# A change to a kernel

A Trainium2 kernel in raw Bass. Each change is traced through the code before it is run; then its result is given, and at the end why.

## The inputs

From the reference program:

~~~python
D_MODEL = 2048
BATCH = 1
SEQ = 256
DEPTH = 1
D_MIX = D_MODEL
D_POOL = D_MIX // 4
D_HYENA = 3 * D_MIX // 8
D_GMLP = D_MIX - D_POOL - D_HYENA
POOL_WINDOWS = (2, 4, 8, 16)
N_POOL_GROUPS = len(POOL_WINDOWS)
POOL_GROUP_DIM = D_POOL // N_POOL_GROUPS
HYENA_GROUP_DIM = 128
N_HYENA_GROUPS = D_HYENA // HYENA_GROUP_DIM
FILTER_BANDS = 16
FILTER_EMB = 1 + 2 * FILTER_BANDS
FILTER_HIDDEN = 64
DECAY_TARGET = 1e-2
FAST_DECAY_PCT = 0.3
SLOW_DECAY_PCT = 1.5
CHUNK = 128
GMLP_HEAD_DIM = 128
N_GMLP_HEADS = D_GMLP // GMLP_HEAD_DIM
D_IN_PROJ = D_POOL + 3 * D_HYENA + 2 * D_GMLP
D_FF = 5632
CONV_WIDTH = 3
RMS_EPS = 1e-6
LN_EPS = 1e-5
CHUNK_2 = 64
N_MEM = 256
NORM_EPS = 1e-6
NEG_INF = -1e30
A_HEADS = 8
A_HEAD_DIM = 128
A_WIDTH = A_HEADS * A_HEAD_DIM
A_LEFT_CHUNKS = 8
A_BAND = (A_LEFT_CHUNKS + 1) * CHUNK_2
REL_CLIP = 128
B_HEADS = 16
B_HEAD_DIM = 64
B_WIDTH = B_HEADS * B_HEAD_DIM
DECAY_LORA = 64
ICLR_LORA = 64
GN_EPS = 64e-5
C_HEADS = 4
C_HEAD_DIM = 256
def setup_inputs(seed=0):
    out = dict(first_inputs(seed))
    for name, value in second_inputs(seed + 1).items():
        if name != "x":
            out[name + "_2"] = value
    return out
def setup_inputs(seed=0):
    import zlib
    import numpy as np
    out = dict(_drawn_inputs(seed))
    spreads = {}
    factors = {'pool_b': 5.084,
     'hy_short_b': 6.621,
     'hy_filt_freq1': 8.0,
     'hy_filt_freq2': 8.0,
     'gm_ln_g': 2.891,
     'gm_ln_b': 7.042,
     'ffn_conv_b': 4.235,
     'a_q_g_2': 8.0,
     'a_k_g_2': 8.0,
     'b_mu_w_2': 64.0,
     'b_k_k_2': 64.0,
     'b_k_a_2': 12.271,
     'b_ln_b_2': 22.113,
     'mem_norm_g_2': 8.0,
     'c_q_g_2': 8.0,
     'c_k_g_2': 8.0,
     'a_rel_bias_2': 8.0,
     'b_w2_2': 5.691,
     'b_ln_w_2': 4.678}
    for name, (base, spread) in spreads.items():
        noise = np.random.default_rng([zlib.crc32(name.encode()), seed]).standard_normal(out[name].shape)
        drawn = base * np.exp(spread * noise) if base else spread * noise
        out[name] = jnp.asarray(drawn.astype(out[name].dtype))
    for name, factor in factors.items():
        out[name] = (out[name] * factor).astype(out[name].dtype)
    return out
~~~

## The kernel

This version passes the check below. Parts that the changes do not touch are left out, as marked.

~~~python
from contextlib import ExitStack, contextmanager
from itertools import count
import numpy as np
import concourse.bass as bass
from concourse import mybir
ALU = mybir.AluOpType
ACT = mybir.ActivationFunctionType
F32 = mybir.dt.float32
F32R = mybir.dt.float32r
AX_X = mybir.AxisListType.X
P = 128
T = 256
D = 2048
KT = D // P
HY = 6
D_HY = HY * P
# ... lines 17 to 20 left out
HEADS_A = 8
HEADS_C = 4
SUB = 8
NEG = -1e30
TWO_PI = 2.0 * np.pi
ROUND = float(1.5 * 2 ** 23)
PI_HI = 6.28125
PI_LO = float(np.float32(TWO_PI - PI_HI))
PI_CUT = 3.1415925
RING = 4
UK = 4
UN = 256
U_IN = 17 * 4
U_OUT = 8 * 4
U_UP = FF_HALF * 4
U_DOWN = 4 * 11
U_LORA = 4
U_RA = HEADS_A * 16
U_MEM = 8 * 4
U_C = HEADS_C * 8
U_MERGE = 8 * 18
UNITS = U_IN + U_OUT + 2 * (U_UP + U_DOWN) + U_LORA + U_RA + U_MEM + U_C + U_MERGE + U_OUT
PARAMS = [("norm_mix", 16), ("pool_b", 4), ("pool_scale", 4), ("hy_w", 54), ("hy_b", 18), ("hy_skip", 6),
          ("gm_g", 6), ("gm_b", 6), ("norm_ffn", 16), ("ffn", 8 * FF_TILES), ("norm_final", 16),
          ("norm_g", 16), ("mem_g", 16), ("rwkv", 80), ("mu_wa", 1), ("w0", 8), ("a0", 8), ("aq_g", 1),
          ("ak_g", 1), ("cq_g", 2), ("ck_g", 2), ("f_b1", 1), ("f_fr1", 1), ("f_b2", 1), ("f_fr2", 1)]
COL = {}
_at = 0
for _name, _n in PARAMS:
    COL[_name] = _at
    _at += _n
NPAR = _at
# ... lines 53 to 62 left out
def const_tables():
# ... lines 64 to 68 left out
    block = (rh // SUB) == (ch // SUB)
    parts = {
        "ident": eye, "upper": rh < ch, "upper_in": block & (rh < ch), "lower_in": block & (rh > ch),
        "lower_out": (rh > ch) & ~block, "ident64": rh == ch, "upper_eq": rh <= ch,
# ... lines 73 to 75 left out
    return np.concatenate([parts[n].astype(np.float32) for n, _ in CONSTS], axis=1)
def hyena_tables():
# ... lines 78 to 82 left out
    freqs = np.concatenate([np.arange(P), np.arange(T - 1, P - 1, -1)])
    times = np.concatenate([np.arange(0, T, 2), np.arange(1, T, 2)])
    forward = [tab[:, freqs].reshape(P, 2, T) for tab in (cos, sin)]
    inverse = [(tab.T / T)[:, times].reshape(2, P, T).transpose(1, 0, 2) for tab in (cos, sin)]
# ... lines 87 to 91 left out
    feat = np.concatenate([tt, np.cos(fw), -np.sin(fw)], axis=-1).astype(f32)
    lo = np.log(1e-2)
    deltas = np.linspace(lo / 1.5, lo / 0.3, D_HY, dtype=f32)
    decay = np.exp(-(tt * np.abs(deltas)[None, :]).astype(np.float64)).astype(f32)
    decay = decay.reshape(P, 2, D_HY)
    inv = np.zeros((4, T), f32)
    for g, win in enumerate((2, 4, 8, 16)):
# ... lines 99 to 101 left out
    return tables, feat.T, decay, np.broadcast_to(inv, (P, 4, T))
# ... lines 103 to 122 left out
        before = {k: base.get(k, 0) + extra.get(k, 0) for k in keys}
# ... lines 124 to 132 left out
def build(nc, a):
    out_ap = a["out"]
    with ExitStack() as ctx:
        def sb(name, shape, dt=F32):
            return ctx.enter_context(nc.sbuf_tensor(name, shape, dt))
        def sem(name):
            return ctx.enter_context(nc.semaphore(name))
        banks = [ctx.enter_context(nc.psum_tensor(f"bank{i}", [P, 512], F32)) for i in range(8)]
        raw = [sb(f"raw{i}", [P, UK, UN]) for i in range(RING)]
        w_hi = [sb(f"w_hi{i}", [P, UK, UN], F32R) for i in range(RING)]
        w_lo = [sb(f"w_lo{i}", [P, UK, UN], F32R) for i in range(RING)]
        x = sb("x", [P, KT, T])
        par = sb("par", [P, NPAR])
# ... lines 146 to 154 left out
        def place(name, shape, at, dt=F32):
            size = 4 * int(np.prod(shape[1:]))
            assert at + size <= usable, (name, at + size, usable)
            placed[name] = at + size
            return nc.alloc_sbuf_tensor_at(name, shape, dt, offset=arena_at + at)
        K = 1024
# ... lines 161 to 169 left out
        ln_root = place("ln_root", [P, T], 16 * K)
        z1 = place("z1", [P, HY, T], 38 * K)
        zv = place("zv", [P, HY, T], 44 * K)
        k_re = place("k_re", [P, 2, D_HY], 50 * K)
        k_im = place("k_im", [P, 2, D_HY], 56 * K)
        dft = place("dft", [P, 4, 2, T], 62 * K)
        decay = place("decay", [P, 2, D_HY], 70 * K)
        f_fwd = place("f_fwd", [P, 2, D_HY], 76 * K)
        f_bwd = place("f_bwd", [P, 2, D_HY], 82 * K)
        f_sum = place("f_sum", [P, 2, D_HY], 88 * K)
        feat = place("feat", [33, T], 94 * K)
        fw1 = place("fw1", [33, 64], 95 * K)
        fw2 = place("fw2", [64, 64], 95 * K + 256)
        fh = [place(f"fh{i}", [64, T], (96 + i) * K) for i in range(4)]
        fw3 = place("fw3", [64, 2 * D_HY], 16 * K)
        gv = place("gv", [P, HY, T], 70 * K)
        gu = place("gu", [P, HY, T], 76 * K)
        gsq = place("gsq", [P, HY, T], 82 * K)
        gvt = place("gvt", [P, 2, D_HY], 82 * K)
        zt = place("zt", [P, 2, D_HY], 88 * K)
        ws = place("ws", [P, HY, P], 94 * K)
        pw = place("pw", [P, 4, P], 97 * K)
        bs = place("bs", [P, HY, P], 99 * K)
        prod = [place(f"prod{i}", [P, 384], (38 + 6) * K + 1536 * i) for i in range(4)]
        mix = place("mix", [P, 2, T], 44 * K)
        PW = 272
# ... lines 196 to 239 left out
        for n, w in (("pr", 257), ("pk", 257), ("pv", 257), ("t0", 256), ("r", 256), ("k0", 256), ("v", 256),
                     ("k2", 256), ("kk", 256), ("sqrk", 512), (None, 256), ("ep", 260), ("en", 256),
# ... lines 242 to 290 left out
        psum_for_dve = sem("psum_for_dve")
# ... lines 292 to 302 left out
        filt_in = sem("filt_in")
        tables_in = sem("tables_in")
# ... lines 305 to 332 left out
        LAST_FILTER = ((3, 4, 5, 6), (7, 2, 3, 4))
# ... lines 334 to 336 left out
        def col(name, i=0):
            return par[:, bass.ds(COL[name] + i, 1)]
# ... lines 339 to 341 left out
        def by_parity(ap2d):
            return ap2d.rearrange("p (t e) -> p e t", e=2)
        def b4(bank):
            return banks[bank][:, :].rearrange("p (c t) -> p c t", c=4)
        HALVES = (slice(0, 64), slice(64, P))
        STATE = (2, 6)
        OUT = (6, 2)
        def b64(bank):
            return banks[bank][:, 0:NCH * CHUNK].rearrange("p (c t) -> p c t", c=NCH)
        def upper64(bank):
            return banks[bank][:, T:T + NCH * CHUNK].rearrange("p (c t) -> p c t", c=NCH)
        def out_of(h):
            return banks[OUT[h]][HALVES[h], T:2 * T]
        def bcast(ap2d, n):
            return ap2d.unsqueeze(1).broadcast_to([P, n, ap2d.shape[1]])
        final_fill = {}
        block = ctx.enter_context(nc.Block())
        @block.gpsimd
        def _(pool):
            pool.wait_ge(landed[1], 16)
            for dst, src in ((feat[:, :], "feat"), (fw1[:, :], "fw1"), (fw2[:, :], "fw2")):
                pool.dma_start(dst, a[src]).then_inc(filt_in, 16)
            pool.wait_ge(landed[3], 2 * 16)
            for dst, src in ((fw3[:, :], "fw3"), (decay[:, :, :], "decay"), (dft[:, :, :, :], "dft")):
                pool.dma_start(dst, a[src]).then_inc(tables_in, 16)
            pool.wait_ge(free_early, 1)
            for dst, src in ((ws[:, :, :], "ws"), (pw[:, :, :], "pw")):
                pool.dma_start(dst, a[src]).then_inc(mixer_in, 16)
            pool.dma_start(bs[:, :, :].rearrange("p e q -> p (e q)"), a["bs"].broadcast_to([P, HY * P]))\
                .then_inc(mixer_in, 16)
            pool.wait_ge(free_inv, 1)
            pool.dma_start(inv[:, :, :], a["inv"]).then_inc(inv_in, 16)
            pool.wait_ge(free_mem, 1)
            for c in range(4):
                cs = slice(4 * c, 4 * c + 4)
# ... lines 377 to 382 left out
        @block.tensor
        def _(pe):
            n = Counts(pe)
            slots = count()
            def mm(out, lhsT, rhs, start=True, stop=True):
                return pe.matmul(out, lhsT, rhs, start=start, stop=stop, skip_group_check=True)
            def unit(bank, k0, hi, lo, first, last, tiles=2, fresh=True):
                slot = next(slots) % RING
                pe.wait_ge(split_done, n.next("split"))
                o = p2(bank)
                for kk in range(UK):
                    for t in range(tiles):
                        wh = w_hi[slot][:, kk, t * P:(t + 1) * P]
                        wl = w_lo[slot][:, kk, t * P:(t + 1) * P]
                        rh, rl = hi[:, k0 + kk, :], lo[:, k0 + kk, :]
                        mm(o[:, t, :], wh, rh, first and kk == 0 and t == 0, False)
                        mm(o[:, t, :], wh, rl, False, False)
                        m = mm(o[:, t, :], wl, rh, False, last and kk == UK - 1 and t == tiles - 1)
                m.then_inc(unit_used, 1)
            def group(bank, hi, lo, k0=0, units=4, tiles=2, filled=True, arriving=False, ready=None, then=None, after=None):
                if filled:
                    pe.wait_ge(bank_read[bank], n.now(("fill", bank)))
                n.next(("fill", bank))
                for u in range(units):
                    if arriving:
# ... lines 408 to 410 left out
                    unit(bank, k0 + UK * u, hi, lo, u == 0, u == units - 1, tiles)
# ... lines 412 to 415 left out
            def from_dve(k=1):
                pe.wait_ge(dve_for_pe, n.next("dve", k))
            def from_act(k=1):
                pe.wait_ge(act_for_pe, n.next("act", k))
            def norm_sums(*accs, k=2):
                from_dve()
                for i, src in enumerate(accs):
                    for t in range(k):
                        m = mm(banks[2][:, i * T:(i + 1) * T], con_("ones"), src[:, t, :], t == 0, t == k - 1)
                m.then_inc(psum_for_act, 1)
            def first_sums():
                pe.wait_ge(tab_in, 32)
                norm_sums(acc)
            group(0, h_hi, h_lo, filled=False, arriving=True)
            pe.wait_ge(filt_in, 3 * 16)
            mm(banks[3][0:64, 0:T], fw1[:, :], feat[:, :]).then_inc(psum_for_dve, 1)
            group(1, h_hi, h_lo, filled=False, then=(1, first_sums))
            pe.wait_ge(ones_rounded, 1)
            from_act()
            mm(banks[3][0:64, 0:T], fw2[:, :], fh[3][:, :]).then_inc(psum_for_dve, 1)
            group(0, h_hi, h_lo)
            from_act()
            pe.wait_ge(tables_in, 3 * 16)
            def filter_products(c, *qs):
                for q in qs:
                    mm(banks[LAST_FILTER[c][q]][:, 0:384], by_parity(fh[3][:, :])[:, c, :],
                       fw3[:, q * 384:(q + 1) * 384]).then_inc(psum_for_dve, 1)
            def banks_again():
                from_dve(2)
                filter_products(1, 2, 3)
            filter_products(0, 0, 1, 2, 3)
            filter_products(1, 0, 1)
            group(1, h_hi, h_lo, then=(0, banks_again))
            from_dve(6)
            from_dve()
            for tab, src in ((0, f_sum), (1, f_bwd)):
                for odd in range(2):
                    for c in range(2):
                        if tab and odd:
                            pe.wait_ge(even_kept, c + 1)
                        mm(banks[FILTER_BANKS[tab][odd][c]][:, 0:384], dft[:, tab, odd, 0:P],
                           src[:, odd, c * 384:(c + 1) * 384]).then_inc(psum_for_dve if odd else psum_for_act, 1)
            for p in range(4, 9):
                group(p % 2, h_hi, h_lo)
            group(1, h_hi, h_lo)
            from_dve()
            for c in range(2):
                for half in range(2):
                    b = 3 + 2 * c + half
                    for j in range(3):
                        m = pe.transpose(banks[b][:, j * P:(j + 1) * P], by_parity(z1[:, 3 * half + j, :])[:, c, :],
# ... lines 467 to 471 left out
            for i, (f, c) in enumerate(((0, 0), (0, 1), (1, 0), (1, 1))):
                if i >= 2:
                    from_dve()
                for part in range(2):
                    b = 3 + 2 * (i % 2) + part
                    for k in range(2):
                        m = mm(banks[b][:, 0:384], dft[:, part, k, f * P:(f + 1) * P],
                               zt[:, k, c * 384:(c + 1) * 384], k == 0, k == 1)
                m.then_inc(psum_for_dve, 1)
            group(0, h_hi, h_lo)
            from_dve(3)
            for j in range(HY):
                for odd in range(2):
                    o = banks[3 + j // 2][:, (j % 2) * T + odd * P:(j % 2) * T + (odd + 1) * P]
                    mm(o, k_re[:, odd, j * P:(j + 1) * P], dft[:, 2, 0, odd * P:(odd + 1) * P], True, False)
                    m = mm(o, k_im[:, odd, j * P:(j + 1) * P], dft[:, 3, 0, odd * P:(odd + 1) * P], False, True)
                if j % 2:
                    m.then_inc(psum_for_dve, 1)
# ... lines 490 to 492 left out
            m.then_inc(psum_for_dve, 1)
# ... lines 494 to 510 left out
            for e in range(HY):
# ... lines 512 to 514 left out
                if e % 2:
                    m.then_inc(psum_for_dve, 1)
# ... lines 517 to 519 left out
            m.then_inc(psum_for_dve, 1)
# ... lines 521 to 532 left out
            for half in range(2):
# ... lines 534 to 537 left out
                        group(b, h_hi, h_lo)
                for q in range(4):
                    pair = (1, 0) if q % 2 else (2, 3)
                    for b in pair:
                        if half or q or b != 3:
                            pe.wait_ge(bank_read[b], n.now(("fill", b)))
                        n.next(("fill", b))
                    for u in range(11):
                        slot = next(slots) % RING
                        if q == 0:
                            pe.wait_ge(hidden_ready, n.next("hidden", 2))
                        pe.wait_ge(split_done, n.next("split"))
                        wh4 = w_hi[slot][:, :, :].rearrange("p k n -> p (k n)").rearrange("p (k n) -> p k n", k=2)
                        wl4 = w_lo[slot][:, :, :].rearrange("p k n -> p (k n)").rearrange("p (k n) -> p k n", k=2)
                        for kk in range(2):
                            for t in range(4):
                                o = p2(pair[t // 2])[:, t % 2, :]
                                wh, wl = wh4[:, kk, t * P:(t + 1) * P], wl4[:, kk, t * P:(t + 1) * P]
                                rh, rl = m_hi[:, 2 * u + kk, :], m_lo[:, 2 * u + kk, :]
                                mm(o, wh, rh, u == 0 and kk == 0 and t % 2 == 0, False)
                                mm(o, wh, rl, False, False)
                                m = mm(o, wl, rh, False, u == 10 and kk == 1 and t % 2 == 1)
                        m.then_inc(unit_used, 1)
                        if half and (q, u) == (1, 9):
                            norm_sums(memacc)
            ident = con_("ident")
            def channel_sums(src, bank=7):
                for s in range(2):
                    m = mm(banks[bank][:, 0:T], con_("ones"), src[:, s, :], s == 0, s == 1)
# ... lines 567 to 602 left out
            def product(out, lhs, rhs):
                return lambda hs, c: mm(out[hs, c, :], lhs(hs, c), rhs(hs, c))
            def of(t):
                return lambda hs, c: t[hs, c, :]
            def eye(hs, c):
                return con_("ident64")[hs, :]
            def less_mean(hs, c):
                return con_("center")[hs, hs]
            def corners(*products):
                n_, last = len(products), [None] * len(products)
                for j in range(n_):
                    turns = [(j, 0), ((j + 1) % n_, 1)]
                    for c in range(NCH):
                        for i, h in (turns if j == 0 else turns[::-1]):
                            last[i] = products[i](HALVES[h], c)
                return last
            part_slot = []
            def part(k, half=None, hi=h_hi, lo=h_lo, banks_of=(0, 1, 0, 1)):
                bank = banks_of[k // 4]
                if half != 1:
                    if k % 4 == 0:
                        pe.wait_ge(bank_read[bank], n.now(("fill", bank)))
                        n.next(("fill", bank))
                    pe.wait_ge(split_done, n.next("split"))
                    part_slot.append(next(slots) % RING)
                slot = part_slot[-1]
                o = p2(bank)
                for kk in {None: range(4), 0: range(2), 1: range(2, 4)}[half]:
                    for t in range(2):
                        wh = w_hi[slot][:, kk, t * P:(t + 1) * P]
                        wl = w_lo[slot][:, kk, t * P:(t + 1) * P]
                        rh, rl = hi[:, (k % 4) * UK + kk, :], lo[:, (k % 4) * UK + kk, :]
                        mm(o[:, t, :], wh, rh, k % 4 == 0 and kk == 0 and t == 0, False)
                        mm(o[:, t, :], wh, rl, False, False)
                        m = mm(o[:, t, :], wl, rh, False, k % 4 == 3 and kk == 3 and t == 1)
                if half != 0:
                    m.then_inc(unit_used, 1)
            def two_halves(ones):
                mm(banks[7][:, :], ones[:, :], s_hi[:, :, :].rearrange("p s t -> p (s t)"), True, False)
                return mm(banks[7][:, :], ones[:, :], s_lo[:, :, :].rearrange("p s t -> p (s t)"), False, True)
            def heads(k):
                part(k)
# ... lines 645 to 651 left out
            def chain_of(w):
                def sa_of(c):
                    return SA[:, c % 2, :] if c else w["SA0"][:, 0, :]
                def state(c):
                    for h in range(2):
                        hs = HALVES[h]
                        mm(banks[STATE[h]][hs, 0:CHUNK], w["Bt"][hs, c, :], sa_of(c)[hs, :], True, False)
                    for h in range(2):
                        hs = HALVES[h]
                        t = mm(banks[STATE[h]][hs, 0:CHUNK], w["Kk"][hs, c, :], w["Vt"][hs, c, :], False, True)
                    t.then_inc(psum_for_dve, 1)
                def output(c):
                    cs = slice(c * CHUNK, (c + 1) * CHUNK)
                    for h in (1, 0):
                        hs = HALVES[h]
                        mm(out_of(h)[:, cs], sa_of(c)[hs, :], w["BKb"][hs, c, :], True, False)
                    if c:
                        for h in (1, 0):
                            hs = HALVES[h]
                            mm(out_of(h)[:, cs], S[hs, c % 2, :], w["r"][hs, c, :], False, False)
                    for h in (1, 0):
                        hs = HALVES[h]
                        t = mm(out_of(h)[:, cs], w["Vt"][hs, c, :], w["BKk"][hs, c, :], False, True)
                    return t
                def solve(c):
                    for h in range(2):
                        hs = HALVES[h]
                        t = mm(banks[STATE[h]][hs, 0:CHUNK], w["sol"][hs, c, :], S[hs, c % 2, :])
                    t.then_inc(psum_for_dve, 1)
                return state, output, solve
            def late(units, g):
# ... lines 683 to 686 left out
                a_ = lambda hs, c: small["a"][hs, c * CHUNK:(c + 1) * CHUNK]
                v_ = lambda hs, c: small["v"][hs, c * CHUNK:(c + 1) * CHUNK]
# ... lines 689 to 694 left out
                p.then_inc(psum_for_dve, 1)
                q.then_inc(psum_for_dve, 1)
                p, q = corners(product(b64(4), a_, m["b"]), product(upper64(7), v_, less_mean))
                p.then_inc(psum_for_dve, 1)
# ... lines 699 to 717 left out
                p.then_inc(psum_for_dve, 1)
# ... lines 719 to 728 left out
                p.then_inc(psum_for_dve, 1)
                q.then_inc(psum_for_act, 1)
                mm(banks[7][:, 0:P], qk[:, 0, 0:P], qk[:, 1, 0:P])
                mm(banks[7][:, P:P + T], qk[:, 0, P:T], qk[:, 1, :]).then_inc(psum_for_dve, 1)
# ... lines 733 to 739 left out
                p.then_inc(psum_for_dve, 1)
# ... lines 741 to 757 left out
                p.then_inc(psum_for_dve, 1)
                q.then_inc(psum_for_dve, 1)
# ... lines 760 to 765 left out
                p.then_inc(psum_for_dve, 1)
                q.then_inc(psum_for_act, 1)
                from_dve()
                for i, o in enumerate((0, P, 2 * P)):
# ... lines 770 to 778 left out
                p.then_inc(psum_for_dve, 1)
# ... lines 780 to 783 left out
                mm(banks[5][:, P:T], av_t[:, 1, :], prt[:, T:T + P], False, True).then_inc(psum_for_dve, 1)
# ... lines 785 to 848 left out
            def scores(h):
# ... lines 850 to 854 left out
                m.then_inc(psum_for_dve, 1)
# ... lines 856 to 864 left out
            def attended(h):
# ... lines 866 to 870 left out
                m.then_inc(psum_for_dve, 1)
# ... lines 872 to 910 left out
        @block.sync
        def _(sp):
            sp.dma_start(par[:, 0:KT], a["par"][:, 0:KT]).then_inc(gain_in, 16)
            for s in range(RING):
                sp.dma_start(raw[s][:, :, :], a["units"][s].rearrange("p (k n) -> p k n", k=UK))\
# ... lines 916 to 921 left out
            sp.dma_start(par[:, KT:NPAR], a["par"][:, KT:NPAR]).then_inc(tab_in, 16)
            at = RING
            for first, units in ((RING, FIRST_BLOCK - RING), (MEM_AT, 12), (FIRST_BLOCK, U_LORA), (MEM_AT + 12, 20),
                                 (FIRST_BLOCK + U_LORA, U_RA + U_C), (MEM_AT + U_MEM, U_MERGE + U_OUT)):
                with sp.Fori(0, units // RING) as i:
                    for s in range(RING):
                        sp.wait_ge(split_done, i * RING + (at + s - RING + 1))
                        sp.dma_start(raw[s][:, :, :],
                                     a["units"][i * RING + (first + s)].rearrange("p (k n) -> p k n", k=UK))\
# ... lines 931 to 936 left out
        @block.scalar
        def _(act):
# ... lines 939 to 944 left out
            def split():
                slot = next(slots) % RING
                u = n.next("unit")
                act.wait_ge(landed[slot], n.next(("landed", slot), 16))
                if not isinstance(u, int) or u > RING:
                    act.wait_ge(unit_used, u - RING)
                copy(w_hi[slot][:, :, :], raw[slot][:, :, :]).then_inc(hi_done, 1)
# ... lines 952 to 956 left out
            def psum(k=1):
                act.wait_ge(psum_for_act, n.next("psum", k))
            def from_dve(k=1):
                act.wait_ge(dve_for_act, n.next("dve", k))
# ... lines 961 to 964 left out
            def squares(src, sq, arrived):
                for c in range(4):
                    act.wait_ge(arrived[c], 16)
                    cs = slice(4 * c, 4 * c + 4)
                    to_dve(act.activation(sq[:, cs, :], src[:, cs, :], ACT.Square))
            def root_of_mean(dst, src):
                psum()
                to_dve(act.activation(dst, src, ACT.Sqrt, bias=con_("eps6"), scale=1.0 / D))
# ... lines 973 to 980 left out
            act.activation(spare[:, 0:1], col("norm_mix", 0), ACT.Identity)
            for c in range(4):
                split()
                for t in range(4 * c, 4 * c + 4):
# ... lines 985 to 988 left out
                    to_dve(act.activation(h_hi[:, t, :], x[:, t, :], ACT.Identity, scale=col("norm_mix", t)))
# ... lines 990 to 1004 left out
            def hyena(p):
# ... lines 1006 to 1008 left out
                for s in range(2):
                    m = act.activation(dst[:, j + s, :], rows[:, s, :], ACT.Identity,
                                       bias=col("hy_b", 2 * p + s), scale=col("hy_w", 18 + 2 * p + s))
                to_dve(m)
            def sine():
                from_dve()
                to_pe(act.activation(fh[3][:, :], fh[2][:, :], ACT.Sin))
            sine()
# ... lines 1017 to 1019 left out
            sine()
# ... lines 1021 to 1025 left out
            for tab, dst in enumerate((k_re, k_im)):
# ... lines 1027 to 1063 left out
            to_dve(act.activation(ln_root[:, :], banks[7][:, 0:T], ACT.Sqrt, bias=con_("eps5"), scale=1.0 / D_HY))
# ... lines 1065 to 1092 left out
            def centre_tap(half, tile, q, b):
# ... lines 1094 to 1096 left out
                for s in range(2):
                    m = act.activation(conv_o[:, q, s, :], scaled_up[:, q, s, :], ACT.Identity,
                                       bias=col("ffn", base + (4 * s + 3)), scale=col("ffn", base + (4 * s + 1)))
# ... lines 1100 to 1124 left out
            for half in range(2):
# ... lines 1126 to 1128 left out
                with n.loop(FF_HALF // 2 - 1, land(8) | {"unit": 8, "dve": 4, ("fill", 0): 1, ("fill", 1): 1}) as j:
                    for q, b in enumerate((0, 1)):
# ... lines 1131 to 1158 left out
            def decays(j):
                psum()
                act.activation(yall[:, 8 + j, :], banks[3 + j % 2][:, 0:T], ACT.Sigmoid, bias=col("w0", j))
                to_pe(act.activation(yall[:, j, :], banks[5 + j % 2][:, 0:T], ACT.Sigmoid, bias=col("a0", j)))
# ... lines 1163 to 1224 left out
            def keep(dst, src):
                psum()
                to_pe(copy(flat(dst), src[:, 0:NCH * CHUNK]))
            ep4 = small["ep"][:, :].rearrange("p (c t) -> p c t", c=NCH)
            def heads(k, g, par):
# ... lines 1230 to 1249 left out
                if k == 13:
# ... lines 1251 to 1255 left out
                    act.activation(decay_c[par][:, :, :], cg4[:, :, CHUNK - 1:CHUNK], ACT.Exp, scale=-rate)
# ... lines 1257 to 1268 left out
            def late(units, par, chain=True, tail=False):
                w = chains[par]
# ... lines 1271 to 1321 left out
            def squared_outputs():
                psum()
                for h in range(2):
                    act.activation(small["gsq"][HALVES[h], :], out_of(h), ACT.Square)
                for h in range(2):
                    act.activation(g_hi[HALVES[h], :], out_of(h), ACT.Square)
                copy(small["o"][HALVES[0], :], out_of(0))
                to_dve(copy(small["o"][HALVES[1], :], out_of(1)))
# ... lines 1330 to 1418 left out
        @block.vector
        def _(dve):
            n = Counts(dve)
            slots = count()
            def split():
                slot = next(slots) % RING
                dve.wait_ge(hi_done, n.next("unit"))
                dve.tensor_tensor(w_lo[slot][:, :, :], raw[slot][:, :, :], w_hi[slot][:, :, :].bitcast(F32),
# ... lines 1427 to 1432 left out
            def psum(k=1):
                dve.wait_ge(psum_for_dve, n.next("psum", k))
            def from_act(k=1):
                dve.wait_ge(act_for_dve, n.next("act", k))
            def step(ins):
                ins.then_inc(dve_step, 1)
                n.next("step")
# ... lines 1440 to 1459 left out
            def ts(out, x_, s0, s1=None, op0=ALU.mult, op1=None):
                return dve.tensor_scalar(out, x_, s0, s1, op0) if op1 is None else \
                    dve.tensor_scalar(out, x_, s0, s1, op0, op1)
# ... lines 1463 to 1473 left out
            def normalised(src, gain, f, hi, lo, rt, with_units=False, quarters=range(4)):
                def scaled(c):
                    for t in range(4 * c, 4 * c + 4):
                        m = stt(f[:, t, :], src[:, t, :], gain(t), rt[:, :], ALU.mult, ALU.mult)
# ... lines 1478 to 1491 left out
            def running(tile, first, last=False, gained=False):
# ... lines 1493 to 1498 left out
                if gained:
                    for s in range(2):
                        g2 = gains[:, 0, bass.ds(tile + s, 1)]
                        if first:
                            m = ts(acc_g[:, s, :], acc_x[:, s, :], g2)
# ... lines 1504 to 1508 left out
            for c in range(4):
                split()
                for t in range(4 * c, 4 * c + 4):
                    from_act()
                    m = stt(h_lo[:, t, :], x[:, t, :], col("norm_mix", t), h_hi[:, t, :].bitcast(F32), ALU.mult,
# ... lines 1514 to 1542 left out
            def hyena(p):
                dst = (x0, z1, zv)[p // 3]
                j = 2 * (p % 3)
                b = p % 2
                in_rows(p)
                if p == 0:
                    split()
                from_act()
                last = taps([dst[:, j + s, :] for s in range(2)], b, [col("hy_w", 2 * p + s) for s in range(2)],
                            [col("hy_w", 36 + 2 * p + s) for s in range(2)])
                step(last[0]())
                step(last[1]())
            def sine(b_, fr):
                u, k, r = fh[0][:, :], fh[1][:, :], fh[2][:, :]
                psum()
                step(ts(u, banks[3][0:64, 0:T], col(b_)[0:64, :], col(fr)[0:64, :], ALU.add, ALU.mult))
                settle()
                step(ts(k, u, float(1.0 / TWO_PI), ROUND, ALU.mult, ALU.add))
                settle()
                step(ts(k, k, ROUND, None, ALU.subtract))
                settle()
                step(stt(r, k, -PI_HI, u, ALU.mult, ALU.add))
                settle()
                step(stt(r, k, -PI_LO, r, ALU.mult, ALU.add))
                settle()
                to_act(ts(r, r, PI_CUT, -PI_CUT, ALU.min, ALU.max))
            sine("f_b1", "f_fr1")
            split()
            inverted(root)
            hyena(0)
            split4(2)
            sine("f_b2", "f_fr2")
            hyena(1)
            split4()
            hyena(2)
            dve.wait_ge(tables_in, 3 * 16)
            for c in range(2):
                for q in range(4):
                    psum()
                    dst = f_fwd if q < 2 else f_bwd
                    qs = slice((q % 2) * 384, (q % 2 + 1) * 384)
                    to_pe(tt(dst[:, c, qs], banks[LAST_FILTER[c][q]][:, 0:384], decay[:, c, qs], ALU.mult))
            settle_pe()
            dve.memset(f_bwd[0:1, 0, :], 0.0).then_inc(free_early, 1)
            dve.wait_ge(free_early, 1)
            step(tt(f_sum[:, :, :], f_fwd[:, :, :], f_bwd[:, :, :], ALU.add))
            settle()
            to_pe(tt(f_bwd[:, :, :], f_fwd[:, :, :], f_bwd[:, :, :], ALU.subtract))
            split4()
            hyena(3)
            for tab, dst in enumerate((k_re, k_im)):
# ... lines 1594 to 1608 left out
            for i, (f, c) in enumerate(((0, 0), (0, 1), (1, 0), (1, 1))):
# ... lines 1610 to 1642 left out
            for k in range(3):
                psum()
                for s in range(2):
                    step(stt(mix[:, s, :].rearrange("p (t e) -> p t e", e=2),
                             z1[:, 2 * k + s, :].rearrange("p (t e) -> p t e", e=2), col("hy_skip", 2 * k + s),
# ... lines 1648 to 1658 left out
            for j in range(HY):
                m = stt(gv[:, j, :], banks[6][:, 0:T], -1.0 / D_HY, gv[:, j, :], ALU.mult, ALU.add)
# ... lines 1661 to 1669 left out
            for j in range(HY):
                m = ts(gv[:, j, :], gv[:, j, :], col("gm_g", j), col("gm_b", j), ALU.mult, ALU.add)
# ... lines 1672 to 1686 left out
            for g in range(4):
                src = (pool_a, pool_b, pool_a, pool_b)[g]
                step(tt(pool_d[:, g, :], src[:, g, 8:8 + T], inv[:, g, :], ALU.mult))
# ... lines 1690 to 1710 left out
            for g in range(4):
                m = ts(y_part[:, g, :], banks[6 + g // 2][:, (g % 2) * T:(g % 2 + 1) * T], col("pool_b", g),
                       col("pool_scale", g), ALU.add, ALU.mult)
# ... lines 1714 to 1728 left out
            step(tt(gains[:, 0, :], par[:, COL["norm_final"]:COL["norm_final"] + KT],
                    par[:, COL["norm_final"]:COL["norm_final"] + KT], ALU.mult))
            step(tt(gains[:, 1, :], par[:, COL["norm_final"]:COL["norm_final"] + KT],
                    par[:, COL["norm_g"]:COL["norm_g"] + KT], ALU.mult))
            def gained_pair(tile, gain):
                for s in range(2):
                    one = bass.ds(tile + s, 1)
                    m = ts(scratch2[:, one, :], x[:, one, :], gain(tile + s))
# ... lines 1737 to 1741 left out
            with n.loop(4, {"unit": 8, ("fill", 0): 1, ("fill", 1): 1, "step": 4, "act": 2, "to_act": 2,
                            "to_pe": 2}) as i:
                for q, b in enumerate((1, 0)):
# ... lines 1745 to 1748 left out
                    gained_pair(tile, lambda t: col("norm_ffn", t))
# ... lines 1750 to 1756 left out
            def side_taps(half, tile, q):
# ... lines 1758 to 1760 left out
                for s in range(2):
                    step(stt(o[:, s, 1:T], u[:, s, 0:T - 1], col("ffn", base + 4 * s), o[:, s, 1:T], ALU.mult, ALU.add))
                settle()
                to_act(stt(o[:, 0, 0:T - 1], u[:, 0, 1:T], col("ffn", base + 2), o[:, 0, 0:T - 1], ALU.mult, ALU.add))
                step(stt(o[:, 1, 0:T - 1], u[:, 1, 1:T], col("ffn", base + 6), o[:, 1, 0:T - 1], ALU.mult, ALU.add))
# ... lines 1766 to 1780 left out
            def memory_low(q, u):
# ... lines 1782 to 1785 left out
                for c in range(4):
                    for i in range(2):
                        if (q, u) == MEM_SCALED[c][i]:
                            for t in (4 * c + 2 * i, 4 * c + 2 * i + 1):
                                m = stt(scratch3[:, t, :], memx[:, t, :], col("mem_g", t), memroot[:, :], ALU.mult,
# ... lines 1791 to 1796 left out
            for half in range(2):
# ... lines 1798 to 1802 left out
                with n.loop(FF_HALF // 2 - 1, {"unit": 8, "act": 6, "to_act": 4, "step": 6, ("fill", 0): 1,
                                               ("fill", 1): 1}) as j:
                    for q, b in enumerate((1, 0)):
# ... lines 1806 to 1811 left out
                for q in range(4):
# ... lines 1813 to 1818 left out
                    for s, b in enumerate(pair):
# ... lines 1820 to 1822 left out
                    for s, b in enumerate(pair):
# ... lines 1824 to 1828 left out
            def keys_scaled(g):
# ... lines 1830 to 1833 left out
                for s in range(2):
                    t = mk[:, 2 * g + s, :]
                    m = stt(t, t, col("ck_g", s), mroots[:, g, :], ALU.mult, ALU.mult)
# ... lines 1837 to 1842 left out
            step(ts(root3[:, :], banks[2][:, 0:T], 1e-6))
# ... lines 1844 to 1860 left out
            to_act(stt(lt[:, :], lt[:, :], col("mu_wa"), lx[:, 1:T + 1], ALU.mult, ALU.add))
# ... lines 1862 to 1865 left out
            def residual_normed(ts_):
                for t in ts_:
                    step(stt(x[:, t, :], x[:, t, :], col("norm_final", t), root2[:, :], ALU.mult, ALU.mult))
            a4, b4_ = (t.rearrange("p g (c t) -> p (g c) t", t=CHUNK)
                        for t in (yall[:, 8:16, :], ping[:, :, :]))
            def prefix(k):
                src, dst = ((a4, b4_), (b4_, a4))[k % 2]
                s = 1 << k
                step(tt(dst[:, :, s:CHUNK], src[:, :, s:CHUNK], src[:, :, 0:CHUNK - s], ALU.add))
                step(dve.tensor_copy(dst[:, :, 0:s], src[:, :, 0:s]))
# ... lines 1876 to 1883 left out
            def rw_of(g):
                return lambda c: col("rwkv", g * RW_COLS + c)
            def keys_of(g):
# ... lines 1887 to 1897 left out
                step(ts(sm["kk"][:, :], sm["k0"][:, :], rw(K_K)))
                step(ts(sm["t0"][:, :], icl_g, 1.0, rw(K_A), ALU.subtract, ALU.mult))
                settle()
                step(tt(sm["sq"], sm["kk"][:, :], sm["kk"][:, :], ALU.mult))
# ... lines 1902 to 1906 left out
            def heads(k, g, par):
                w = chains[par]
# ... lines 1909 to 1921 left out
                if k == 10:
                    dve.wait_ge(head_sums, n.next("sums"))
                    to_act(ts(sm["sq"], banks[7][:, 0:T], 1e-24, None, ALU.max))
                    settle()
                    tt(sm["rk"], banks[7][:, T:2 * T], sm["v"][:, :], ALU.mult).then_inc(sums_read, 1)
                if k == 11:
# ... lines 1928 to 1930 left out
                    step(tt(sm["kk"][:, :], sm["kk"][:, :], sm["sq"], ALU.mult))
# ... lines 1932 to 1934 left out
                    step(tt(sm["t0"][:, :], sm["kk"][:, :], icl_g, ALU.mult))
                if k == 13:
# ... lines 1937 to 1942 left out
                    step(stt(c4(sm["a"][:, :]), c4(sm["kk"][:, :]), -1.0, ep4[:, :, 0:CHUNK], ALU.mult, ALU.mult))
# ... lines 1944 to 1952 left out
            def chain_of(par):
                w, decay = chains[par], decay_c[par]
                def first_state():
                    psum()
                    for h, sent in ((0, step), (1, to_pe)):
                        hs = HALVES[h]
                        sent(ts(S[hs, 1, :], banks[STATE[h]][hs, 0:CHUNK], decay[hs, 0, :]))
                def solved(c):
                    settle_pe()
                    if c < NCH - 1:
                        step(ts(S_dec[:, :], S[:, c % 2, :], decay[:, c, :]))
                    psum()
                    for h, sent in ((0, step), (1, to_pe)):
                        hs = HALVES[h]
                        sent(tt(SA[hs, c % 2, :], banks[STATE[h]][hs, 0:CHUNK], w["SA0"][hs, c, :], ALU.add))
                def state(c):
                    psum()
                    settle()
                    for h, sent in ((0, step), (1, to_pe)):
                        hs = HALVES[h]
                        sent(stt(S[hs, (c + 1) % 2, :], banks[STATE[h]][hs, 0:CHUNK], decay[hs, c, :], S_dec[hs, :],
# ... lines 1974 to 1978 left out
            def normed_output(g, par):
                w = chains[par]
# ... lines 1981 to 1984 left out
                step(ts(sm["gk"][:, :], sm["gk"][:, :], rw_of(g)(LN_W), rw_of(g)(LN_B), ALU.mult, ALU.add))
# ... lines 1986 to 1991 left out
            def late(units, g, par, chain=True, prepare=None):
                w = chains[par]
                first_state, solved, state = chain_of(1 - par)
# ... lines 1995 to 2008 left out
                step(stt(qk[:, 0, :], qk[:, 0, :], col("aq_g"), qr[:, 0, :], ALU.mult, ALU.mult))
                to_pe(stt(qk[:, 1, :], qk[:, 1, :], col("ak_g"), qr[:, 1, :], ALU.mult, ALU.mult))
# ... lines 2011 to 2034 left out
                to_act(ts(stat[:, 2:4], stat[:, 0:2], -1.0))
# ... lines 2036 to 2050 left out
                step(ts(prb[:, 0:P], prb[:, 0:P], stat[:, 6:7]))
                to_pe(ts(prb[:, P:3 * P], prb[:, P:3 * P], stat[:, 7:8]))
# ... lines 2053 to 2071 left out
                if prepare:
                    for k in range(8, 13):
                        units(k)
                    if chain:
                        normed_output(g - 1, 1 - par)
# ... lines 2077 to 2079 left out
                first_state, solved, state = chain_of(par)
# ... lines 2081 to 2089 left out
                normed_output(g - 1, 1 - par)
# ... lines 2091 to 2097 left out
                normed_output(g, par)
# ... lines 2099 to 2147 left out
            def query_scaled(h):
# ... lines 2149 to 2151 left out
                for s in range(2):
                    q = cqs[:, 2 * h + s, :]
                    m = stt(q, q, col("cq_g", s), croots[:, h, :], ALU.mult, ALU.mult)
                    (step(m) if s == 0 else m.then_inc(query_normed, 1))
            def largest():
# ... lines 2157 to 2160 left out
                to_act(ts(cstat[:, 2:4], cstat[:, 0:2], -1.0 / 16))
            def softmax():
# ... lines 2163 to 2165 left out
                step(ts(cp[:, 0, :], cp[:, 0, :], cstat[:, 6:7]))
                to_pe(ts(cp[:, 1, :], cp[:, 1, :], cstat[:, 7:8]))
# ... lines 2168 to 2243 left out
            dve.wait_ge(unit_used, UNITS)
            read(tt(obuf[:, 14:16, :], x[:, 14:16, :], p2(1), ALU.add), 1)
SHAPES = {"units": (UNITS, P, UK * UN), "xT": (P, KT, T), "memT": (P, KT, T), "par": (P, NPAR),
          "con": (P, NCONST), "feat": (33, T), "fw1": (33, 64), "fw2": (64, 64), "fw3": (64, 2 * D_HY),
          "dft": (P, 4, 2, T), "decay": (P, 2, D_HY), "ws": (P, HY, P), "pw": (P, 4, P), "bs": (1, HY * P),
          "inv": (P, 4, T), "lora": (P, 1024), "bias": (HEADS_A, P, 384)}
def lay_out(v):
    def tiles(vec):
        return np.ascontiguousarray(vec.reshape(-1, P).T)
    def units(w, cols):
        w = w[:, cols].reshape(-1, UK, P, len(cols) // UN, UN)
        return w.transpose(3, 0, 2, 1, 4).reshape(-1, P, UK * UN)
    def cols_of(tile_list):
        return np.concatenate([np.arange(t * P, (t + 1) * P) for t in tile_list])
    def down(w, half):
        w = w[half * FF_HALF * P:(half + 1) * FF_HALF * P].reshape(11, 2, P, 4, 512)
        return w.transpose(3, 0, 2, 1, 4).reshape(-1, P, UK * UN)
    w_in = v["w_in"][0]
    order = list(range(4, 22)) + list(range(28, 34)) + [22, 23] + list(range(4)) + list(range(24, 28))
    parts = [units(w_in, cols_of(order)), units(v["w_out"][0], np.arange(D))]
    up = v["ffn_w_up"][0]
    for half in range(2):
        ts_ = [t for j in range(half * FF_HALF, (half + 1) * FF_HALF) for t in (j, FF_TILES + j)]
        parts += [units(up, cols_of(ts_)), down(v["ffn_w_down"][0], half)]
    w2 = v["w_in_2"][0]
    AQ, AK, AV, AZ, BR, BK_, BV, BZ = (8 * i for i in range(8))
    lora = np.zeros((D, UN), np.float32)
    lora[:, 0:P] = w2[:, 64 * P:65 * P]
    parts.append(units(lora, np.arange(UN)))
    loop = [t for g in range(8) for t in (BR + g, BK_ + g, BV + g, BZ + g, AQ + g, AK + g, AV + g, AZ + g)]
    parts.append(units(w2, cols_of(loop)))
    CQ, GA = 65, 81
    parts.append(units(w2, cols_of(range(CQ, CQ + 16))))
    parts.append(units(v["w_mem_kv_2"][0], np.arange(D)))
    ups = [v[n][0] for n in ("w_up_a_2", "w_up_b_2", "w_up_c_2")]
    for j in range(8):
        for m in range(3):
            t = GA + 16 * m + 2 * j
            parts.append(units(w2, cols_of([t, t + 1])))
            parts.append(units(ups[m], cols_of([2 * j, 2 * j + 1])))
    parts.append(units(v["w_o_2"][0], np.arange(D)))
    stream = np.concatenate(parts)
    par = np.zeros((P, NPAR), np.float32)
    def put(name, cols, at=0):
        par[:cols.shape[0], COL[name] + at:COL[name] + at + cols.shape[1]] = cols
    put("norm_mix", tiles(v["norm_mix"][0]))
    put("pool_b", tiles(v["pool_b"][0]))
    put("pool_scale", tiles(v["pool_scale"][0]))
    for k in range(3):
        put("hy_w", tiles(v["hy_short_w"][0][k]), 18 * k)
    put("hy_b", tiles(v["hy_short_b"][0]))
    put("hy_skip", tiles(v["hy_skip"][0]))
    put("gm_g", tiles(v["gm_ln_g"][0]))
# ... lines 2297 to 2299 left out
    ffn = ffn.reshape(P, 2, FF_TILES, 4).transpose(0, 2, 1, 3).reshape(P, -1)
# ... lines 2301 to 2305 left out
    rows = [mu[0], mu[1], mu[2], v["b_k_k_2"][0], v["b_k_a_2"][0], v["b_r_k_2"][0].reshape(-1), v["b_ln_w_2"][0],
            v["b_ln_b_2"][0]]
    for k, r in enumerate(rows):
        par[:, COL["rwkv"] + k:COL["rwkv"] + 80:RW_COLS] = tiles(r)
    put("mu_wa", np.concatenate([v["b_mu_w_2"][0], v["b_mu_a_2"][0]])[:, None])
# ... lines 2311 to 2314 left out
    for name, key in (("f_b1", "hy_filt_b1"), ("f_fr1", "hy_filt_freq1"), ("f_b2", "hy_filt_b2"),
                      ("f_fr2", "hy_filt_freq2")):
        put(name, v[key][0][:, None])
    dft, feat, decay, inv = hyena_tables()
    q, k = np.arange(T)[:, None], np.arange(T)[None, :]
    rel = v["a_rel_bias_2"][0][:, np.clip(q - k, -P, P) + P]
    bias = np.concatenate([rel[:, 0:P, 0:P], rel[:, P:T, :]], axis=2)
    out = {
        "units": stream,
        "xT": v["x"][0].T.reshape(KT, P, T).transpose(1, 0, 2),
        "memT": v["mem_2"][0].T.reshape(KT, P, T).transpose(1, 0, 2),
        "par": par, "con": const_tables(), "feat": feat, "fw1": v["hy_filt_w1"][0], "fw2": v["hy_filt_w2"][0],
        "fw3": v["hy_filt_w3"][0], "dft": dft, "decay": decay, "inv": inv,
        "ws": v["gm_w_s"][0].transpose(2, 0, 1), "pw": v["pool_w"][0].transpose(1, 0, 2),
        "bs": v["gm_b_s"][0].reshape(1, -1),
        "lora": np.concatenate([v["b_w2_2"][0], v["b_a2_2"][0]]),
# ... lines 2331 to 2333 left out
def kernel(**inputs):
# ... lines 2335 to 2346 left out
    return np.ascontiguousarray(y.transpose(1, 0, 2).reshape(D, T).T)[None]
~~~

## The check

Each version is built for the chip and then run in the instruction-level simulator with its race detector on. The run must end, and the outputs must be finite and agree with the reference within bounds. A version can fail by a data race, a semaphore race, a deadlock, NaN or inf, wrong values, a read of memory that it has not written, or a refusal by the build. The simulator fills memory that was never written with NaN and refuses most reads of bytes that still belong to an earlier tile.

## Change 1, to the kernel above

~~~diff
--- before.py
+++ after.py
@@ -30,6 +30,7 @@
 RING = 4
 UK = 4
 UN = 256
+LINE = 4
 U_IN = 17 * 4
 U_OUT = 8 * 4
 U_UP = FF_HALF * 4
@@ -352,6 +353,8 @@
             return banks[bank][:, T:T + NCH * CHUNK].rearrange("p (c t) -> p c t", c=NCH)
         def out_of(h):
             return banks[OUT[h]][HALVES[h], T:2 * T]
+        def columns(w, block, t):
+            return w[:, block, :].rearrange("p (l t e) -> p t l e", t=2, e=LINE)[:, t, ::-1, ::-1]
         def bcast(ap2d, n):
             return ap2d.unsqueeze(1).broadcast_to([P, n, ap2d.shape[1]])
         final_fill = {}
@@ -392,8 +395,7 @@
                 o = p2(bank)
                 for kk in range(UK):
                     for t in range(tiles):
-                        wh = w_hi[slot][:, kk, t * P:(t + 1) * P]
-                        wl = w_lo[slot][:, kk, t * P:(t + 1) * P]
+                        wh, wl = columns(w_hi[slot], kk, t), columns(w_lo[slot], kk, t)
                         rh, rl = hi[:, k0 + kk, :], lo[:, k0 + kk, :]
                         mm(o[:, t, :], wh, rh, first and kk == 0 and t == 0, False)
                         mm(o[:, t, :], wh, rl, False, False)
@@ -547,12 +549,11 @@
                         if q == 0:
                             pe.wait_ge(hidden_ready, n.next("hidden", 2))
                         pe.wait_ge(split_done, n.next("split"))
-                        wh4 = w_hi[slot][:, :, :].rearrange("p k n -> p (k n)").rearrange("p (k n) -> p k n", k=2)
-                        wl4 = w_lo[slot][:, :, :].rearrange("p k n -> p (k n)").rearrange("p (k n) -> p k n", k=2)
                         for kk in range(2):
                             for t in range(4):
                                 o = p2(pair[t // 2])[:, t % 2, :]
-                                wh, wl = wh4[:, kk, t * P:(t + 1) * P], wl4[:, kk, t * P:(t + 1) * P]
+                                block = 2 * kk + t // 2
+                                wh, wl = columns(w_hi[slot], block, t % 2), columns(w_lo[slot], block, t % 2)
                                 rh, rl = m_hi[:, 2 * u + kk, :], m_lo[:, 2 * u + kk, :]
                                 mm(o, wh, rh, u == 0 and kk == 0 and t % 2 == 0, False)
                                 mm(o, wh, rl, False, False)
@@ -629,8 +630,7 @@
                 o = p2(bank)
                 for kk in {None: range(4), 0: range(2), 1: range(2, 4)}[half]:
                     for t in range(2):
-                        wh = w_hi[slot][:, kk, t * P:(t + 1) * P]
-                        wl = w_lo[slot][:, kk, t * P:(t + 1) * P]
+                        wh, wl = columns(w_hi[slot], kk, t), columns(w_lo[slot], kk, t)
                         rh, rl = hi[:, (k % 4) * UK + kk, :], lo[:, (k % 4) * UK + kk, :]
                         mm(o[:, t, :], wh, rh, k % 4 == 0 and kk == 0 and t == 0, False)
                         mm(o[:, t, :], wh, rl, False, False)
@@ -2282,7 +2282,8 @@
             parts.append(units(w2, cols_of([t, t + 1])))
             parts.append(units(ups[m], cols_of([2 * j, 2 * j + 1])))
     parts.append(units(v["w_o_2"][0], np.arange(D)))
-    stream = np.concatenate(parts)
+    stream = np.concatenate(parts).reshape(UNITS, P, UK, 2, P // LINE, LINE)[:, :, :, :, ::-1, ::-1]
+    stream = stream.transpose(0, 1, 2, 4, 3, 5).reshape(UNITS, P, UK * UN)
     par = np.zeros((P, NPAR), np.float32)
     def put(name, cols, at=0):
         par[:cols.shape[0], COL[name] + at:COL[name] + at + cols.shape[1]] = cols
~~~

### Trace

1. The hunks, in the diff's order.
   - Hunk 1 adds the module constant `LINE = 4`.
   - Hunk 2 adds `columns(w, block, t)`, a view of one 256-column block of a weight tile. It splits the block as `(l t e)` with t=2 and e=4, picks one t, and walks l and e backwards.
   - Hunk 3, in `unit`, makes the stationary operands `wh`, `wl` come from `columns(w_hi[slot], kk, t)` and its `w_lo` twin. The outputs are `p2(bank)`.
   - Hunk 4, in the FFN down loop, removes `wh4`/`wl4` and adds `block = 2 * kk + t // 2` with tile `t % 2`. The outputs are `p2(0)` to `p2(3)`.
   - Hunk 5 makes the same replacement in `part`.
   - Hunk 6, on the host, permutes the elements of every unit in `stream` within a partition.
   - No semaphore, wait, buffer or SBUF size changes.

2. Host shapes. `stream` is (UNITS, P, 1024). `.reshape(UNITS, P, UK, 2, P // LINE, LINE)` is (UNITS, 128, 4, 2, 32, 4), and 4·2·32·4 = 1024. The indices are (u, p, k, t, L, E), where the old column is k·256 + t·128 + 4L + E. `[:, :, :, :, ::-1, ::-1]` has six entries: four full axes, then L and E reversed. `transpose(0, 1, 2, 4, 3, 5)` gives (u, p, k, l, t, e), and the reshape copies it to (UNITS, P, 1024). This matches `SHAPES["units"]`. Stored offset k·256 + 8l + 4t + e therefore holds old column k·256 + t·128 + 4(31−l) + (3−e).

3. Device view. `w[:, block, :]` is [128, 256]. With t=2 and e=4, l is 256/8 = 32, so the order (l t e) has offset 8l + 4t + e, which agrees with step 2. After `[:, t, ::-1, ::-1]` the shape is [128, 32, 4], starting at offset 8·31 + 4t + 3 with steps −8 and −1. Output column j = 4a + b reads l = 31−a and e = 3−b. That slot holds old column t·128 + 4a + b = t·128 + j.
   - First, t=0, j=0: offset 251 holds L=0, E=0, which is old column 0.
   - Middle, t=1, j=66 (a=16, b=2): l=15, e=1, offset 120+4+1 = 125 holds L=16, E=2, which is old column 128+66.
   - Last, t=1, j=127: l=0, e=0, offset 4 holds L=31, E=3, which is old column 255.
   
   The two reversals cancel, and all offsets lie in 0..255 of the block.

4. Does a row of the result still mean the same output feature? Stationary column j gives output partition j, and j is unchanged by step 3, so `o[:, t, :]` keeps its partitions. The contraction rows are partitions and neither side permutes them. `rh` and `rl` are untouched.

5. The path from DRAM to the matmul. The DMA uses `rearrange("p (k n) -> p k n", k=UK)` into `raw`. Then `copy(w_hi[slot][:, :, :], raw[slot][:, :, :])` runs, and the Vector instruction forms `w_lo` from `raw` and `w_hi` with all three whole tiles in the same order. These are elementwise, so a permutation passes through and each hi/lo pair stays at the same offset.

6. The down loop, whose units have another layout. `down` reshapes to (11, 2, P, 4, 512) and transposes, so a unit's partition holds kk·512 + n with n in 0..511. The old operand covered kk·512 + t·128 onward.
   - kk=0, t=0: block 0, tile 0, old start 0.
   - kk=0, t=3: block 1, tile 1, 256+128 = 384 = 3·128.
   - kk=1, t=1: block 2, tile 1, 512+128 = 640.
   - kk=1, t=3: block 3, tile 1, 768+128 = 896 = 512+384.
   
   Every case equals the old start. Hunk 6 permutes each 256-column block alike, so `columns` inverts it here as well. `o = p2(pair[t // 2])[:, t % 2, :]` is kept.

7. Does `block = ...` damage the outer `block` made by `nc.Block()`? The assignment is inside the function decorated `@block.tensor`, so it is local there. The decorators `@block.sync`, `@block.scalar` and `@block.vector` are evaluated in `build`, whose name is not rebound. No printed line in the tensor function reads the outer `block`. Inside `columns` it is a parameter.

8. The unit with fewer tiles. The `U_LORA` units have w2 columns in 0..127 and zeros in 128..255. A call with `tiles=1` reads only t=0, which hunk 6 interleaves with the zeros. `columns(..., 0)` picks offsets 8l + e with e in 0..3, which are exactly the t=0 columns. The call itself is left out, but either tile count is served.

9. `part` with halves. `half=0` takes kk 0 and 1, and `half=1` takes kk 2 and 3, each with t 0 and 1. Blocks 0..3 of the slot are all covered as before. The start flag condition and `m.then_inc(unit_used, 1)` are unchanged, so the number and order of matmuls match. The four-slot ring waits (`split_done`, `unit_used`) still cover whole tiles: every byte read was written by the whole-tile copy and subtraction before `split_done`.

10. Do any readers of `w_hi`/`w_lo` keep the old column order? The printed matmul readers are `unit`, the down loop and `part`, and all three are changed. A reader in a left-out tensor line cannot be seen. The header says omitted parts are those the changes do not touch, so no printed line shows a stale reader. Other DRAM inputs (`fw1`, `dft`, `lora`) are laid out separately and are read plainly.

11. Legality of the operand. Dim 0 is still the partition with one row per step, as the Trainium skill's SBUF page requires. The later dims are −8×32 and −1×4, inside the four-dimension tensor layout it describes and well inside a 16-bit step. The start offset is a whole number of 4-byte elements. The page's Fast Weight Load row gives column steps from −1,023 to 1,024 elements in chunks of 32 columns. A chunk is 8 groups of 4 here, and −8 and −1 are both in range, so negative steps are foreseen for weights. The count is 32·4 = 128 columns, the full stationary width. Whether the float32r path puts a further rule on a two-level stationary pattern, the Trainium skill does not say. The same holds for how the builder's slicing lowers `::-1`. This stays the one open risk.

12. PSUM. Accumulation flags, banks and output shapes are the same: `o[:, t, :]` is [128, 256], while the stationary is now [128, 32, 4] instead of [128, 128]. If the builder compares element counts this agrees. A strict two-dimension demand would refuse it, and no printed line shows such a demand. The PSUM output access itself stays contiguous, so bits and zero regions are as before.

13. Weighing. No semaphore or memory lifetime moved, so races, hangs and unwritten reads have no source. The values are the same by steps 3 and 6. The riskiest new access is the doubly reversed [128, 32, 4] stationary view, closed in value by `[:, :, :, :, ::-1, ::-1]` with `transpose(0, 1, 2, 4, 3, 5)`. What remains is a possible refusal of its form. The forecast is that the version passes with unchanged results, and a build refusal is the next likeliest outcome.

Verdict before the run: it passes the check (chance of passing: 71 in 100).

### Result

The version was refused by the build.

~~~text
AssertionError: matmul: the stationary operand (lhsT) lowers to [[1024, 128], [-8, 32], [-1, 4]], which must be a [K, M] pattern with exactly one free dimension (got 3 dims including the partition dim); slice or rearrange lhsT so its free dims merge (the compiler back end: "RHS AP can only have one free dimension")
  line 431, in _: group(0, h_hi, h_lo, filled=False, arriving=True)
  line 413, in group: unit(bank, k0 + UK * u, hi, lo, u == 0, u == units - 1, tiles)
  line 400, in unit: mm(o[:, t, :], wh, rh, first and kk == 0 and t == 0, False)
  line 391, in mm: return pe.matmul(out, lhsT, rhs, start=start, stop=stop, skip_group_check=True)
~~~

## Trying a fix

The build refuses a stationary operand that lowers to [[1024, 128], [-8, 32], [-1, 4]], since `lhsT` may have one free dimension. The 1024 is the partition row of `w_hi`, 4·256. In `columns`, `(l t e)` with t=2 and e=4 puts one tile's groups 8 elements apart. Reversed, a group ends at 8l + 4t and the next starts at 8l + 4t − 5: a jump of −5 among steps of −1, so the dimensions cannot merge. `LINE = 4` and the view in `columns` set this off, and all three callers share them. Step 12 named such a demand only as a possibility. A repair needs one step for all 128 columns. With two tiles interleaved in 256 columns, that takes groups of one element, on the host as on the device.

~~~diff
--- before.py
+++ after.py
@@ -31,5 +31,5 @@
 UK = 4
 UN = 256
-LINE = 4
+LINE = 1
 U_IN = 17 * 4
 U_OUT = 8 * 4
@@ -355,5 +355,5 @@
             return banks[OUT[h]][HALVES[h], T:2 * T]
         def columns(w, block, t):
-            return w[:, block, :].rearrange("p (l t e) -> p t l e", t=2, e=LINE)[:, t, ::-1, ::-1]
+            return w[:, block, :].rearrange("p (l t) -> p t l", t=2)[:, t, ::-1]
         def bcast(ap2d, n):
             return ap2d.unsqueeze(1).broadcast_to([P, n, ap2d.shape[1]])
~~~

The stationary view becomes [[1024, 128], [-2, 128]]. With `LINE = 1` the host stores old column t·128 + 127 − l at offset 2l + t; the view reads l = 127 − j for output j, hence old column t·128 + j. The existing stationary `by_parity(fh[3][:, :])[:, c, :]` already uses step 2. The new risk is a further build rule on a negative or strided float32r weight, or a reader in left-out lines. No semaphore or SBUF size moves, so a pass is likely. Chance of passing: 86 in 100.

The patched version was refused by the build.

~~~text
AssertionError: matmul: the stationary operand (lhsT) lowers to [[1024, 128], [-2, 128]], whose free dimension has a negative step; the compiler back end reads the stationary operand back to front, so lhsT cannot be reversed (the compiler back end: "RHS AP cannot have negative stride")
  line 431, in _: group(0, h_hi, h_lo, filled=False, arriving=True)
  line 413, in group: unit(bank, k0 + UK * u, hi, lo, u == 0, u == units - 1, tiles)
  line 400, in unit: mm(o[:, t, :], wh, rh, first and kk == 0 and t == 0, False)
  line 391, in mm: return pe.matmul(out, lhsT, rhs, start=start, stop=stop, skip_group_check=True)
~~~

### A second try, on top of the first

The first fault is gone: the operand now has one free dimension. A second fault that it hid shows. The message refuses [[1024, 128], [-2, 128]] because the free dimension of `lhsT` has a negative step. The −2 comes from `[:, t, ::-1]` in `columns`, which walks the 2-element spacing of `(l t)` from offset 254 + t downwards. The reversal came with change 1, and all three callers share it. The view must climb, so output column j reads offset 2j + t. The host must then store old column t·128 + l at 2l + t; its `::-1, ::-1` stores t·128 + 127 − l instead. Both reversals must go together, since dropping one would mirror the features inside each tile. The interleaving of the two tiles stays.

~~~diff
--- before.py
+++ after.py
@@ -355,5 +355,5 @@
             return banks[OUT[h]][HALVES[h], T:2 * T]
         def columns(w, block, t):
-            return w[:, block, :].rearrange("p (l t) -> p t l", t=2)[:, t, ::-1]
+            return w[:, block, :].rearrange("p (l t) -> p t l", t=2)[:, t, :]
         def bcast(ap2d, n):
             return ap2d.unsqueeze(1).broadcast_to([P, n, ap2d.shape[1]])
@@ -2283,5 +2283,5 @@
             parts.append(units(ups[m], cols_of([2 * j, 2 * j + 1])))
     parts.append(units(v["w_o_2"][0], np.arange(D)))
-    stream = np.concatenate(parts).reshape(UNITS, P, UK, 2, P // LINE, LINE)[:, :, :, :, ::-1, ::-1]
+    stream = np.concatenate(parts).reshape(UNITS, P, UK, 2, P // LINE, LINE)
     stream = stream.transpose(0, 1, 2, 4, 3, 5).reshape(UNITS, P, UK * UN)
     par = np.zeros((P, NPAR), np.float32)
~~~

The operand becomes [[1024, 128], [2, 128]], one free dimension with a positive step, the form that `by_parity` already gives a stationary operand. The host stores column t·128 + l at 2l + t and the view reads it for output l, so values agree, and the last offset is 255. What remains is a rule peculiar to strided float32r weights, or a left-out reader of the old order. Both seem unlikely. Chance of passing: 90 in 100.

The patched version passed the check.

The run confirms that one free dimension with step 2 is accepted and that the values agree; the patched version was not run on a chip. It cures both faults for the check, which no longer meets either pattern. It gives up the groups of four columns and both reversals, and keeps the two tiles of each block interleaved, now element by element. All three callers use the mended `columns`, so no further place needs mending.

## Why change 1 failed

Two rules of the build decide the case, both on the stationary operand alone: its free dims must merge into one, where the outer step equals inner step times inner count, and that one step must not be negative. `columns` broke both, and the first refusal hid the second. Before the change every operand it replaced was a plain slice of 128 columns with step 1, which met both rules.

On a chip. The build refuses this version, so no program exists and nothing reaches a chip.

The trace in hindsight. Step 11 went wrong. It called the operand legal because the later dims are "inside the four-dimension tensor layout", taking a general operand limit for the stationary operand's own rule. It also credited the Fast Weight Load row to the SBUF page and read it too loosely. That row, on the Trainium skill's tensor-engine page, gives one column step and a chunk step of `-(32*step)`. Eight groups of −8 move 64 elements back, which fits neither −1 nor −8 as that single step.

From the same row step 11 took negative steps as "foreseen for weights". The first try kept the reversal, and its run shows that the build refuses a negative step even on a single free dimension. A range of steps for a load mode does not show what the build accepts.

Step 12 named the right question, a strict two-dimension demand, then set it aside because no printed line shows it. The merge test was never done.

The printed code offered a contrast: `by_parity(fh[3][:, :])[:, c, :]` is a strided stationary operand in the passing kernel, yet it has a single free dimension of step 2, and that step is positive. The patched version takes the same form. Steps 2 and 3 hold. Step 13 ranked a refusal second when it was certain at the first matmul that takes the view.

To carry over. When a change gives a matmul's stationary operand, outside DoubleRow, a rearranged or reversed view, write out its [step, count] pairs and check that the free dims merge into one (outer step equal to inner step times inner count) and that its step is not negative. A single dimension with a positive stride, a reversed dimension and two free dims that do not merge are different cases, and of these the build accepts, outside DoubleRow, only the first.
